# A change to a kernel

A Trainium2 kernel in Tile for eight cores. Each change is traced through the code before it is run; then its result is given, and at the end why.

## The inputs

From the reference program:

~~~python
D_MODEL = 2048
BATCH = 1
SEQ = 256
DEPTH = 1
HEAD_DIM = 128
A_HEADS = 4
MOBA_BLOCK = 256
MOBA_TOPK = 3
MOBA_Q_CHUNK = 64
B_HEADS = 4
FOX_Q_BLOCK = 128
CONV_CH = 512
CONV_WIDTH = 31
D_Q_HEADS = 8
D_KV_HEADS = 2
D_HEAD_DIM = 64
WINDOW = 128
N_BUCKETS = 32
MAX_DISTANCE = 1024
N_BIAS_HEADS = A_HEADS + D_Q_HEADS
N_BRANCHES = 4
D_FF = -(-8 * D_MODEL // (3 * 256)) * 256
RMS_EPS = 1e-6
LN_EPS = 1e-5
A_W = A_HEADS * HEAD_DIM
B_W = B_HEADS * HEAD_DIM
D_QW = D_Q_HEADS * D_HEAD_DIM
D_KVW = D_KV_HEADS * D_HEAD_DIM
IN_SPLITS = (A_W, A_W, A_W, B_W, B_W, B_W, B_HEADS, 2 * CONV_CH, D_QW, D_KVW, D_KVW, N_BRANCHES * D_MODEL)
IN_OFFSETS = tuple(int(v) for v in np.cumsum(IN_SPLITS)[:-1])
IN_W = int(sum(IN_SPLITS))
kernel_name = 'hybrid_gated_moba_fox_conformer_swa'
_drawn_inputs = setup_float32
def setup_float32(seed: int = 0) -> dict:
    key = jax.random.key(0)
    ks = jax.random.split(key, 24)
    d = D_MODEL
    return {
        'x': _normal(ks[0], (BATCH, SEQ, d), 1.0),
        'c': _normal(ks[1], (BATCH, d), 1.0),
        'rel_bias': _normal(ks[2], (N_BUCKETS, N_BIAS_HEADS), 0.5),
        'w_mod': _normal(ks[3], (DEPTH, d, 6 * d), 0.5 * d ** -0.5),
        'b_mod': _normal(ks[4], (DEPTH, 6 * d), 0.02),
        'mix_norm_pre': 1.0 + _normal(ks[5], (DEPTH, d), 0.05),
        'mix_norm_post': 1.0 + _normal(ks[6], (DEPTH, d), 0.05),
        'w_in': _normal(ks[7], (DEPTH, d, IN_W), d ** -0.5),
        'fox_bias': jax.random.uniform(ks[8], (DEPTH, B_HEADS), jnp.float32, minval=1.0, maxval=4.0),
        'conv_w': _normal(ks[9], (DEPTH, CONV_WIDTH, CONV_CH), CONV_WIDTH ** -0.5),
        'conv_b': _normal(ks[10], (DEPTH, CONV_CH), 0.02),
        'conv_ln_g': 1.0 + _normal(ks[11], (DEPTH, CONV_CH), 0.05),
        'conv_ln_b': _normal(ks[12], (DEPTH, CONV_CH), 0.02),
        'sinks': _normal(ks[13], (DEPTH, D_Q_HEADS), 1.0),
        'w_branch_a': _normal(ks[14], (DEPTH, A_W, d), A_W ** -0.5),
        'w_branch_b': _normal(ks[15], (DEPTH, B_W, d), B_W ** -0.5),
        'w_branch_c': _normal(ks[16], (DEPTH, CONV_CH, d), CONV_CH ** -0.5),
        'w_branch_d': _normal(ks[17], (DEPTH, D_QW, d), D_QW ** -0.5),
        'w_out': _normal(ks[18], (DEPTH, d, d), d ** -0.5),
        'ffn_norm_pre': 1.0 + _normal(ks[19], (DEPTH, d), 0.05),
        'ffn_norm_post': 1.0 + _normal(ks[20], (DEPTH, d), 0.05),
        'w_ffn_gate': _normal(ks[21], (DEPTH, d, D_FF), d ** -0.5),
        'w_ffn_up': _normal(ks[22], (DEPTH, d, D_FF), d ** -0.5),
        'w_ffn_down': _normal(ks[23], (DEPTH, D_FF, d), D_FF ** -0.5),
    }
def setup_float32(seed=0):
    import zlib
    import numpy as np
    out = dict(_drawn_inputs(seed))
    spreads = {}
    factors = {'mix_norm_pre': 3.018,
     'mix_norm_post': 3.629,
     'conv_b': 7.81,
     'conv_ln_g': 5.115,
     'conv_ln_b': 27.658,
     'sinks': 22.089,
     'ffn_norm_pre': 2.962,
     'ffn_norm_post': 4.12}
    for name, (base, spread) in spreads.items():
        noise = np.random.default_rng([zlib.crc32(name.encode()), seed]).standard_normal(out[name].shape)
        drawn = base * np.exp(spread * noise) if base else spread * noise
        out[name] = __import__('jax').numpy.asarray(drawn.astype(out[name].dtype))
    for name, factor in factors.items():
        out[name] = (out[name] * factor).astype(out[name].dtype)
    return out
def setup_inputs():
    return {k: jnp.asarray(v).astype(jnp.bfloat16) for k, v in setup_float32(0).items()}
~~~

## The kernel

This version passes the check below. Parts that the changes do not touch are left out, as marked.

~~~python
import math
from concourse import mybir, bass, masks
BF = mybir.dt.bfloat16
F32 = mybir.dt.float32
AF = mybir.ActivationFunctionType
OP = mybir.AluOpType
AX = mybir.AxisListType
ET = mybir.EngineType
AXES = ("core_a", "core_b", "hbm")
G8 = [list(range(8))]
NEG = -1.0e30
D = 2048
FF = 704
OFF_BF = 3072
# ... lines 15 to 23 left out
def input_shard_spec():
    col = (None, None, AXES)
    row = (None, AXES, None)
    return {
        "w_branch_a": col, "w_branch_b": col, "w_branch_c": col, "w_branch_d": col,
        "w_out": row, "w_ffn_gate": col, "w_ffn_up": col, "w_ffn_down": row,
# ... lines 30 to 34 left out
def kernel(tc, ins, outs):
    nc = tc.nc
    out = outs[0]
    V, S, T, P, SP = nc.vector, nc.scalar, nc.tensor, nc.gpsimd, nc.sync
    pid = nc.partition_id()
    grp = pid // 4
    hh = pid % 4
    w_in = ins["w_in"]
    with tc.sbuf_pool(name="sb", bufs=1) as sb, tc.psum_pool(name="ps", bufs=8) as pp, \
# ... lines 44 to 49 left out
        def warm(n):
            w = bank("warm")
            for _ in range(n):
                T.matmul(w[:, 0:256], lhsT=ones[:], rhs=tri[:], start=True, stop=True)
        def wload(out_, in_, depth=4):
            i = SP.dma_start(out=out_, in_=in_, allow_slow_non_contiguous=True)
            if len(chain) >= depth:
                tc.add_manual_dep(i.ins, chain[-depth].name,
                                  mybir.DependencyInfo(mybir.DependencyClass.Sync, mybir.DependencyReason.DATA), reason="depth")
            chain.append(i.ins)
        def hold(ap):
            V.memset(ap, 0.0)
        def exchange(name, dst, src, pats):
            with tc.collective(replica_groups=G8, shared_outs=list(dst), sems=1, stream=name) as cc:
                (r,) = cc.sems
                tot = 0
                for d, s, kw in zip(dst, src, pats):
                    tot += cc.remote_dma_broadcast_einops(d, s, remote_sem=r, **kw)
                cc.wait_inc(r, tot, acquire=list(dst))
        AG = dict(repeat="R p f -> S p R f")
        def modw(sec, q):
            return ins["w_mod"][0, 1024 * q:1024 * q + 1024, bass.ds(pid * 256 + sec * 2048, 256)].rearrange("(c p) f -> p c f", p=128)
        def modw4(sec, q):
            return ins["w_mod"][0, 512 * q:512 * q + 512, bass.ds(pid * 256 + sec * 2048, 256)].rearrange("(c p) f -> p c f", p=128)
        def small(out_, in_):
            SP.dma_start(out=out_, in_=in_, allow_slow_non_contiguous=True)
# ... lines 76 to 79 left out
        foxb = sb.tile([128, 1], BF, name="foxb")
        sink = sb.tile([128, 1], BF, name="sink")
        lnv = sb.tile([128, 2, 4], BF, name="lnv")
        m1 = [sb.tile([128, 8, 512], BF, name=f"m1{i}", tag="m8", bufs=3) for i in range(2)]
        x_sb = sb.tile([128, 2, D], BF, name="x_sb", tag="xA")
        vrow = [(0, "mix_norm_pre"), (2, "mix_norm_post"), (4, "ffn_norm_pre"), (6, "ffn_norm_post")]
        def vload(i, nm):
            small(v1[i:i + 2], ins[nm][0, :].rearrange("(k p) -> k p", p=128))
        wload(x_sb[:, 0], ins["x"][0, 0:128, :])
        small(v0[:], ins["c"][0, :].rearrange("(k p) -> k p", p=128))
        wload(m1[0][:, :, 0:256], modw(0, 0))
        wload(m1[0][:, :, 256:512], modw(1, 0), depth=3)
        vload(*vrow[0])
        small(v1[8:20], ins["b_mod"][0, :].rearrange("(s r) -> s r", s=6)[:, bass.ds(pid * 256, 256)].rearrange("s (k p) -> s k p", p=128))
        wload(x_sb[:, 1], ins["x"][0, 128:256, :], depth=3)
        vload(*vrow[1])
        vload(*vrow[2])
        vload(*vrow[3])
# ... lines 98 to 104 stand in the diff
            if q == 2:
                small(rel[:, :, 0:1], ins["rel_bias"][:, bass.ds(hh, 1)].unsqueeze(0))
# ... lines 107 to 113 stand in the diff
            if q == 1:
                small(sink[:], ins["sinks"][0:1, 0:1].to_broadcast([128, 1]))
# ... lines 116 to 123 stand in the diff
        V.memset(mhalf[:], -0.5)
        ones = sb.tile([128, 128], BF, name="ones")
        V.memset(ones[:], 1.0)
        ones32 = sb.tile([128, 128], F32, name="ones32")
        V.memset(ones32[:], 1.0)
        tri = sb.tile([128, 256], BF, name="tri")
        V.memset(tri[:], -1.0)
        P.affine_select(out=tri[:], in_=tri[:], pattern=[[1, 256]], compare_op=OP.is_ge, fill=0.0, base=0, channel_multiplier=-1)
# ... lines 132 to 135 left out
        V.tensor_copy(out=flb[:], in_=flagt[:, bass.ds(pid, 1)])
        fla = sb.tile([128, 1], F32, name="fla")
        V.tensor_scalar(out=fla[:], in0=flb[:], scalar1=-1.0, scalar2=1.0, op0=OP.mult, op1=OP.add)
# ... lines 139 to 142 left out
        junk1 = sb.tile([128, 1], F32, name="junk1")
        S.activation(out=junk1[:], in_=mhalf[:, 0:1], func=AF.Tanh)
        def mod_cols(psum, n, lhs):
            for k in range(16):
                for b in range(n):
                    T.matmul(psum[:, b:b + 1], lhsT=lhs(k, b), rhs=ca[:, k:k + 1], start=k == 0 and b == 0, stop=k == 15 and b == n - 1)
# ... lines 149 to 151 left out
        xn = sb.tile([128, 2, D], BF, name="xn", tag="xB")
# ... lines 153 to 157 left out
        def mod1_mm(q, sec):
            for k in range(8 * q, 8 * q + 8):
                for b in (2 * sec, 2 * sec + 1):
                    T.matmul(mps[:, b:b + 1], lhsT=m1[q][:, k % 8, 128 * b:128 * b + 128], rhs=ca[:, k:k + 1],
# ... lines 162 to 166 left out
        def norm1_r(h):
            V.tensor_scalar(out=rst[:, h:h + 1], in0=ssq[:, h, 0:1], scalar1=ssq[:, h, 1:2], scalar2=1.0 / D, op0=OP.add, op1=OP.mult)
            V.tensor_scalar(out=rst[:, h:h + 1], in0=rst[:, h:h + 1], scalar1=1e-6, scalar2=None, op0=OP.add)
            P.tensor_tensor(out=rst[:, h:h + 1], in0=rst[:, h:h + 1], in1=mhalf[:, 0:1], op=OP.pow)
            V.tensor_scalar(out=xn[:, h], in0=x_sb[:, h], scalar1=rst[:, h:h + 1], scalar2=None, op0=OP.mult)
        def norm1_t(h):
            for k in range(16):
                T.transpose(tps(k)[:, h * 128:h * 128 + 128], xn[:, h, 128 * k:128 * k + 128], ident[:])
        norm1_sq(0)
        vcp = bank16("vcp")
        T.transpose(vcp[:, 0:16], v0[:], ident[0:16, 0:16])
        vc = sb.tile([128, 36], F32, name="vc")
        V.tensor_copy(out=vc[:, 0:16], in_=vcp[:, 0:16])
        cth = sb.tile([128, 16], F32, name="cth")
        S.activation(out=cth[:], in_=vc[:, 0:16], func=AF.Tanh, scale=0.5)
        ca = sb.tile([128, 16], BF, name="ca")
        ch = sb.tile([128, 16], F32, name="ch")
        V.tensor_scalar(out=ch[:], in0=vc[:, 0:16], scalar1=0.5, scalar2=None, op0=OP.mult)
        V.scalar_tensor_tensor(out=ca[:], in0=cth[:], scalar=1.0, in1=ch[:], op0=OP.add, op1=OP.mult)
        norm1_r(0)
        s16 = sb.tile([128, 16], F32, name="s16")
        V.tensor_reduce(out=s16[:], in_=ident[:].rearrange("p (r t) -> p t r", t=16), axis=AX.X, op=OP.add)
# ... lines 189 to 192 left out
        for u in range(2):
            V.tensor_copy(out=sel[:, u, 16 * u:16 * u + 16], in_=s16[:])
            V.tensor_copy(out=selx[:, u, 16 * u:16 * u + 16], in_=ident[:, bass.ds(pid * 16, 16)])
        selp = sb.tile([128, 64], BF, name="selp")
        V.tensor_copy(out=selp[:], in_=ident[:, bass.ds((pid % 2) * 64, 64)])
        selg = sb.tile([128, 64], BF, name="selg")
        V.tensor_copy(out=selg[:], in_=ident[:, bass.ds(grp * 64, 64)])
# ... lines 200 to 203 left out
        T.transpose(vcp1[:, 0:20], v1[:], ident[0:20, 0:20])
        V.tensor_copy(out=vc[:, 16:36], in_=vcp1[:, 0:20])
# ... lines 206 to 208 left out
        V.tensor_copy(out=mgv[:, 2:4], in_=vc[:, 16:18])
        V.tensor_copy(out=mbv[:, 0:2], in_=vc[:, 24:26])
        V.scalar_tensor_tensor(out=mbv[:, 2:4], in0=vc[:, 26:28], scalar=1.0, in1=vc[:, 16:18], op0=OP.add, op1=OP.mult)
# ... lines 212 to 217 left out
        V.tensor_tensor(out=mcs[:], in0=mps[:, 0:4], in1=mgv[:], op=OP.mult)
        V.tensor_tensor(out=mcs[:], in0=mcs[:], in1=mbv[:], op=OP.add)
        exchange("m", [modc[:]], [mcs[:]], [AG])
        norm1_t(1)
        warm(8)
        hT = sb.tile([128, 16, 256], BF, name="hT", tag="H")
        KO = (0, 10, 1, 11, 2, 3, 12, 4, 5, 13, 6, 14, 7, 8, 15, 9)
        for k in KO:
            R, b = k // 2, k % 2
            if k >= 10:
                S.activation(out=hT[:, k], in_=tps(k), func=AF.Identity, scale=modc[:, R, 2 + b:3 + b], bias=modc[:, R, b:b + 1])
            else:
                V.tensor_scalar(out=hT[:, k], in0=tps(k), scalar1=modc[:, R, 2 + b:3 + b], scalar2=modc[:, R, b:b + 1], op0=OP.mult, op1=OP.add)
# ... lines 231 to 237 stand in the diff
            V.tensor_copy(out=rv[:, k, 255:271], in_=relf[:, k, 0:16])
            for b, st in starts.items():
                if st >= lim or b < 16:
                    continue
                en = min([s for s in starts.values() if s > st] + [lim])
                V.tensor_copy(out=rv[:, k, 255 + st:255 + en], in_=relf[:, k, b:b + 1].to_broadcast([1, en - st]))
        SP.dma_start(out=rvd[:, :].unsqueeze(0), in_=rv[:])
        wg = []
        for q in range(4):
            t = sb.tile([128, 4, 1408], BF, name=f"wg{q}", tag="W4", bufs=4)
            for br in range(4):
                wload(t[:, :, 256 * br:256 * br + 256],
                      w_in[0, 512 * q:512 * q + 512, bass.ds(pid * 256 + OFF_GL + 2048 * br, 256)].rearrange("(c p) f -> p c f", p=128))
            wg.append(t)
# ... lines 252 to 292 stand in the diff
        V.tensor_scalar(out=v2c[:], in0=v2p[:, 0:32], scalar1=0.5, scalar2=None, op0=OP.mult)
        cvb = sb.tile([128, 1], F32, name="cvb")
        V.tensor_copy(out=cvb[:], in_=v2p[:, 31:32])
        lnh = sb.tile([128, 8], F32, name="lnh")
        V.tensor_scalar(out=lnh[:], in0=lnv[:].rearrange("p i c -> p (i c)"), scalar1=0.5, scalar2=None, op0=OP.mult)
        dgc = sb.tile([128, 31, 128], BF, name="dgc", tag="dg")
        def diag(a, b):
# ... lines 300 to 308 stand in the diff
        Lh = sb.tile([128, 2, 2, 128], BF, name="Lh")
# ... lines 310 to 316 stand in the diff
            S.activation(out=abs_[:, bass.ds(grp * 4 + (i + 4 - hh) % 4, 1)], in_=p_ab[:, 0:256].unsqueeze(1), func=AF.Copy)
        proj_ab(0)
# ... lines 319 to 325 stand in the diff
        V.scalar_tensor_tensor(out=hp[64:128, 0:158], in0=th[:, 98:256], scalar=1.0, in1=p_ag[0:64, 98:256], op0=OP.add, op1=OP.mult)
# ... lines 327 to 337 stand in the diff
        V.tensor_copy(out=dkT[:], in_=p_dv[0:64, 256:512])
        dvv = sb.tile([128, 2, 64], BF, name="dvv")
        V.tensor_copy(out=dvv[:].rearrange("p h f -> p (h f)"), in_=p_dv[:, 0:128])
# ... lines 341 to 347 stand in the diff
        V.tensor_scalar(out=nsink[:], in0=sink[:], scalar1=-1.0, scalar2=None, op0=OP.mult)
        ident32 = sb.tile([128, 128], F32, name="ident32")
        V.tensor_copy(out=ident32[:], in_=ident[:])
        gsum = sb.tile([128, 8, 16], F32, name="gsum")
        V.tensor_scalar(out=gsum[:], in0=s16[:].unsqueeze(1).to_broadcast([128, 8, 16]), scalar1=1.0 / D, scalar2=None, op0=OP.mult)
        gp = [[bank(f"gp{h}{i}") for i in range(2)] for h in range(2)]
        def gates(h, q, brs=range(4)):
            for br in brs:
                for b in range(2):
                    dst = gp[h][br // 2][:, 256 * (br % 2) + 128 * b:256 * (br % 2) + 128 * b + 128]
                    for k in range(4 * q, 4 * q + 4):
                        T.matmul(dst, lhsT=wg[q][:, k % 4, 256 * br + 128 * b:256 * br + 128 * b + 128], rhs=hT[:, k, 128 * h:128 * h + 128],
# ... lines 360 to 363 left out
        class Att:
            def __init__(s, nm, q, k, vv, tk, is_b, dst, dh, scale):
                s.nm, s.q, s.k, s.vv, s.tk, s.is_b, s.dst, s.dh, s.scale = nm, q, k, vv, tk, is_b, dst, dh, scale
            def scores(s):
                s.sp = sp = bank(s.nm + "s")
                T.matmul(sp[:, 0:128], lhsT=s.q(0), rhs=s.k(0, 128), start=True, stop=not s.is_b)
                if s.is_b:
                    for i in range(2):
                        T.matmul(sp[:, 0:128], lhsT=Lh[:, 0, i], rhs=tri[:, 0:128], start=False, stop=i == 1)
                T.matmul(sp[:, 128:384], lhsT=s.q(1), rhs=s.k(0, 256), start=True, stop=not s.is_b)
                if s.is_b:
                    for i in range(2):
                        T.matmul(sp[:, 128:384], lhsT=Lh[:, 0, i], rhs=tri[:, 0:256], start=False, stop=False)
                    for i in range(2):
                        T.matmul(sp[:, 256:384], lhsT=Lh[:, 1, i], rhs=tri[:, 0:128], start=False, stop=i == 1)
            def softmax(s):
                nm, sp, tk = s.nm, s.sp, s.tk
                ls = sb.tile([128, 384], F32, name=nm + "ls", tag="ls")
                V.scalar_tensor_tensor(out=ls[:, 0:128], in0=sp[:, 0:128], scalar=s.scale, in1=toep[:, tk, 127::-1], op0=OP.mult, op1=OP.add)
                V.scalar_tensor_tensor(out=ls[:, 128:384], in0=sp[:, 128:384], scalar=s.scale, in1=toep[:, tk, ::-1], op0=OP.mult, op1=OP.add)
                nm_ = sb.tile([128, 2], F32, name=nm + "nm")
                V.tensor_reduce(out=nm_[:, 0:1], in_=ls[:, 0:128], axis=AX.X, op=OP.max, negate=True)
                V.tensor_reduce(out=nm_[:, 1:2], in_=ls[:, 128:384], axis=AX.X, op=OP.max, negate=True)
# ... lines 387 to 390 left out
                S.activation(out=pe[:, 0:128], in_=ls[:, 0:128], func=AF.Exp, bias=nm_[:, 0:1], accum_out=rs[:, 0:1])
                S.activation(out=pe[:, 128:384], in_=ls[:, 128:384], func=AF.Exp, bias=nm_[:, 1:2], accum_out=rs[:, 1:2])
                if not s.is_b:
                    es = sb.tile([128, 2], F32, name=nm + "es")
                    S.activation(out=es[:], in_=nm_[:], func=AF.Exp, bias=sink32[:])
                    V.tensor_tensor(out=rs[:], in0=rs[:], in1=es[:], op=OP.add)
# ... lines 397 to 400 left out
            def transpose(s, act=False):
                pt = bank16(s.nm + "pt")
                for i in range(3):
                    T.transpose(pt[:, 128 * i:128 * i + 128], s.pn[:, 128 * i:128 * i + 128], ident[:])
                s.pts = sb.tile([128, 384], BF, name=s.nm + "pts")
                if act:
                    S.activation(out=s.pts[:], in_=pt[:, 0:384], func=AF.Copy)
                else:
                    V.tensor_copy(out=s.pts[:], in_=pt[:, 0:384])
            def pv(s):
                op = bank(s.nm + "o")
                T.matmul(op[0:s.dh, 0:256], lhsT=s.vv[:, 0], rhs=s.pts[:, 0:256], start=True, stop=False)
                T.matmul(op[0:s.dh, 128:256], lhsT=s.vv[:, 1], rhs=s.pts[:, 256:384], start=False, stop=True)
                S.activation(out=s.dst, in_=op[0:s.dh, 0:256], func=AF.Copy)
        jq = grp * 4 + (hh + 1) // 4
        jk = grp * 4 + 1 + hh // 2
        jv = grp * 4 + 3 - (4 - hh) // 4
        vv = sb.tile([128, 2, 128], BF, name="vv")
        att_d = Att("d", lambda h: dqT[:, 128 * h:128 * h + 128], lambda a, b: dkT[:, a:b], dvv, 1, False, d_o[:], 64, 1.0)
        att_b = Att("b", lambda h: abr[:, bass.ds(jq, 1), 128 * h:128 * h + 128], lambda a, b: abr[:, bass.ds(jk, 1), a:b],
                    vv, 0, True, ab_o[:], 128, 1.0 / SQD)
        p_c = bank("p_c")
        for w in range(31):
            T.matmul(p_c[:, 0:128], lhsT=dgc[:, w], rhs=hp[:, w:w + 128], start=w == 0, stop=w == 30)
        S.activation(out=c_o[:, 0:128], in_=p_c[0:64, 0:128], func=AF.Identity, bias=cvb[0:64])
        S.activation(out=c_o[:, 128:256], in_=p_c[64:128, 0:128], func=AF.Identity, bias=cvb[64:128])
        cg = sb.tile([128, 4, 256], BF, name="cg")
        exchange("c", [cg[:]], [c_o[:]], [dict(repeat="R (p c) f -> S (R p) c f", sizes=dict(p=16))])
# ... lines 429 to 433 left out
        for h in range(2):
            T.transpose(vtp[:, 128 * h:128 * h + 128], abr[:, bass.ds(jv, 1), 128 * h:128 * h + 128], ident[:])
        S.activation(out=vv[:].rearrange("p h f -> p (h f)"), in_=vtp[:, 0:256], func=AF.Copy)
# ... lines 437 to 440 left out
        dg = sb.tile([128, 4, 256], BF, name="dg")
        att_d.pv()
        exchange("d", [dg[:]], [d_o[:]], [dict(repeat="R (p c) f -> S (R p) c f", sizes=dict(p=16))])
# ... lines 444 to 456 left out
        V.tensor_scalar(out=st[:], in0=lnp[:, 0:4], scalar1=1.0 / 512, scalar2=None, op0=OP.mult)
        va = sb.tile([128, 2], F32, name="va")
        V.tensor_tensor(out=va[:], in0=st[:, 0:2], in1=st[:, 0:2], op=OP.mult)
        V.tensor_tensor(out=va[:], in0=st[:, 2:4], in1=va[:], op=OP.subtract)
        V.tensor_scalar(out=va[:], in0=va[:], scalar1=0.0, scalar2=1e-5, op0=OP.max, op1=OP.add)
        P.tensor_tensor(out=va[:], in0=va[:], in1=mhalf[:], op=OP.pow)
        nb = sb.tile([128, 2], F32, name="nb")
        V.tensor_tensor(out=nb[:], in0=st[:, 0:2], in1=va[:], op=OP.mult)
# ... lines 465 to 498 left out
        S.activation(out=xo[:].rearrange("p h f -> p (h f)"), in_=xop[:], func=AF.Copy)
# ... lines 500 to 503 left out
        ms = [sb.tile([128, 8, 512], BF, name=f"ms{i}", tag="m8", bufs=3) for i in range(2)]
# ... lines 505 to 508 left out
        for q in range(4):
            t = sb.tile([128, 4, 1408], BF, name=f"wgu{q}", tag="W4", bufs=4)
            SP.dma_start(out=t[:, :, 704:768], in_=ins["w_ffn_up"][0, 512 * q:512 * q + 512, 640:704].rearrange("(c p) f -> p c f", p=128), allow_slow_non_contiguous=True)
            for k in range(4):
                for nm, o, a, n in (("w_ffn_gate", 0, 0, 704), ("w_ffn_up", 768, 0, 640)):
                    wload(t[:, k, o:o + n], ins[nm][0, 512 * q + 128 * k:512 * q + 128 * k + 128, a:a + n], depth=5)
            wgu.append(t)
        h2g = sb.tile([128, 2, 8, 256], BF, name="h2g", tag="m8", bufs=3)
        P.memset(h2g[0:1, 0, 0, 0:1], 0.0)
        mf = sb.tile([128, 16, 256], BF, name="mf", tag="m8", bufs=3)
        wdn = sb.tile([128, 6, D], BF, name="wdn", tag="Q")
        for u in range(2):
            cs = slice(1024 * u, 1024 * u + 1024)
            for i in range(5):
                wload(wdn[:, i, cs], ins["w_ffn_down"][0, 128 * i:128 * i + 128, cs])
            wload(wdn[0:64, 5, cs], ins["w_ffn_down"][0, 640:704, cs])
            if u == 0:
                for q in range(4):
                    wload(mf[:, 4 * q:4 * q + 4], modw4(5, q))
        yT = sb.tile([128, 2, 2, 128], BF, name="yT")
        ysum = [sb.tile([128, 256], F32, name=f"ys{h}", tag="ys", bufs=2) for h in range(2)]
        srcs = [(0, wa, lambda c: abg[:, c]), (1, wb, lambda c: abg[:, 4 + c]), (3, wd, lambda c: dg[:, c]), (2, wc, lambda c: yc[:, c])]
        bps = {}
        def branch(i, h):
            branch_mm(i, h)
            branch_v(i, h)
        def branch_mm(i, h):
            br, w, fn = srcs[i]
            bp = bps[i, h] = bank(f"br{br}{h}")
            for b in range(2):
                for c in range(4):
                    T.matmul(bp[:, 128 * b:128 * b + 128], lhsT=w[:, c, 128 * b:128 * b + 128], rhs=fn(c)[:, 128 * h:128 * h + 128], start=c == 0, stop=c == 3)
        def branch_v(i, h):
            br = srcs[i][0]
            ys = ysum[h]
            bpv = bps[i, h][:, 0:256].rearrange("p (b t) -> p b t", b=2)
            if i == 0:
                V.scalar_tensor_tensor(out=ys[:].rearrange("p (b t) -> p b t", b=2), in0=gt[:, h, br // 2, 256 * (br % 2):256 * (br % 2) + 256].rearrange("p (b t) -> p b t", b=2), scalar=1.0, in1=bpv, op0=OP.add, op1=OP.mult)
            else:
                yt = sb.tile([128, 256], F32, name=f"yt{h}{i}", tag="yt", bufs=2)
                V.scalar_tensor_tensor(out=yt[:].rearrange("p (b t) -> p b t", b=2), in0=gt[:, h, br // 2, 256 * (br % 2):256 * (br % 2) + 256].rearrange("p (b t) -> p b t", b=2), scalar=1.0, in1=bpv, op0=OP.add, op1=OP.mult)
                V.tensor_tensor(out=ys[:] if i < 3 else yT[:, h].rearrange("p b t -> p (b t)"), in0=ys[:], in1=yt[:], op=OP.add)
        part_w = {}
        def project(nm, h, lhs, w, nk, klast, scale, pieces=1, hook=None):
            part, rcv = part_w[nm]
            w512 = 2048 // pieces
            for c in range(4):
# ... lines 556 to 558 left out
                for k in range(nk):
                    kp = klast if k == nk - 1 else 128
                    T.matmul(o[:], lhsT=lhs(k)[0:kp], rhs=w[0:kp, k, 512 * c:512 * c + 512], start=k == 0, stop=k == nk - 1)
                if c % 2 == 0:
                    S.activation(out=part[:, h, 512 * c:512 * c + 512], in_=o[:], func=AF.Copy, scale=scale)
                else:
                    V.tensor_scalar(out=part[:, h, 512 * c:512 * c + 512], in0=o[:], scalar1=scale, scalar2=None, op0=OP.mult)
                if (512 * c + 512) % w512 == 0:
                    cs = slice(512 * c + 512 - w512, 512 * c + 512)
                    exchange(f"{nm}{h}{c}", [rcv[:, h, cs]], [part[:, h, cs]], [dict(rearrange="R (S t) f -> S (R t) f")])
        def reduce_part(nm, h):
            rcv = part_w[nm][1]
            red = bank(f"{nm}red{h}")
            for c in range(4):
                for u in range(2):
                    T.matmul(red[32 * c:32 * c + 32, 0:256], lhsT=sel[:, u], rhs=rcv[:, h, 512 * c + 256 * u:512 * c + 256 * u + 256], start=u == 0, stop=u == 1,
                             tile_position=(0, 32 * c))
            return red
        def gate_bc(nm, w, bcol, gcol, gg):
# ... lines 578 to 580 left out
            V.tensor_tensor(out=gc[:], in0=gps[:, 0:2], in1=vc[:, bcol:bcol + 2], op=OP.add)
            V.tensor_tensor(out=gc[:], in0=gc[:], in1=vc[:, gcol:gcol + 2], op=OP.mult)
            exchange(nm, [gg[:]], [gc[:]], [AG])
            return gg
        def gate_rows(nm, gg):
            gb = sb.tile([128, 2, 8, 16], F32, name=nm + "b", tag="gb")
            for b in range(2):
                V.tensor_copy(out=gb[:, b], in_=gg[:, :, b:b + 1].to_broadcast([128, 8, 16]))
            bp = bank(nm + "bp")
            for b in range(2):
                T.matmul(bp[:, 128 * b:128 * b + 128], lhsT=gb[:, b].rearrange("p c t -> p (c t)"), rhs=ident32[:], start=True, stop=True)
            bc = sb.tile([128, 256], F32, name=nm + "bc")
            S.activation(out=bc[:], in_=bp[:, 0:256], func=AF.Copy)
# ... lines 594 to 596 left out
        ggf = sb.tile([128, 8, 2], F32, name="ggf")
        part_w["o"] = (sb.tile([128, 2, D], BF, name="opart", tag="xA"), sb.tile([128, 2, D], BF, name="orcv", tag="xB"))
        hold(part_w["o"][1][0:1, 0, 0:1])
        for i in range(3):
            branch(i, 0)
        hold(ggm[0:1, 0, 0:1])
        branch(3, 0)
        lnorm_a(1)
        gates(1, 1, (0, 1))
# ... lines 606 to 611 stand in the diff
        hF = sb.tile([128, 2, 16, 128], BF, name="hF", tag="dg")
        h2t = {}
        modf = sb.tile([128, 8, 4], F32, name="modf")
        hold(modf[0:1, 0, 0:1])
        msb = []
        def mod_ffn_mm(a, b):
            if not msb:
                msb.append(bank("msp"))
            for k in range(a, b):
                for j in range(4):
                    T.matmul(msb[0][:, j:j + 1], lhsT=ms[k // 8][:, k % 8, 128 * j:128 * j + 128], rhs=ca[:, k:k + 1], start=k == 0 and j == 0, stop=k == 15 and j == 3)
        def mod_ffn():
# ... lines 624 to 626 left out
            V.tensor_tensor(out=fcs[:, 0:2], in0=msp[:, 0:2], in1=vc[:, 30:32], op=OP.add)
            V.tensor_tensor(out=fct[:], in0=msp[:, 2:4], in1=vc[:, 32:34], op=OP.add)
            V.scalar_tensor_tensor(out=fcs[:, 2:4], in0=fct[:], scalar=1.0, in1=vc[:, 20:22], op0=OP.add, op1=OP.mult)
            exchange("mf", [modf[:]], [fcs[:]], [AG])
        tts = {}
        mst = {}
        def mid(h):
            red = reduce_part("o", h)
            ss = sst[:, h]
            jk = sb.tile([128, 256], BF, name=f"jk{h}", tag="junk", bufs=2)
            jk2 = sb.tile([128, 256], BF, name=f"jk2{h}", tag="junk2")
            tt = sb.tile([128, 256], F32, name=f"tt{h}", tag="tt")
            V.tensor_tensor(out=tt[:], in0=red[:, 0:256], in1=bcm[:], op=OP.mult)
            S.activation(out=jk[:], in_=red[:, 0:256], func=AF.Square, accum_out=ss[:, 0:1])
            S.activation(out=jk[:], in_=tt[:], func=AF.Square, accum_out=ss[:, 1:2])
            V.scalar_tensor_tensor(out=jk2[:], in0=tt[:], scalar=2.0, in1=xo[:, h], op0=OP.mult, op1=OP.mult, accum_out=ss[:, 2:3])
            tts[h] = tt
        def midb(h):
            ss, tt = sst[:, h], tts[h]
            if h == 1:
                hold(h2g[0:1, 1, 0, 0:1])
            tot = bank(f"tot{h}")
            T.matmul(tot[:, 0:4], lhsT=gsum[:].rearrange("p c q -> p (c q)"), rhs=ss, start=True, stop=True)
            ts = sb.tile([128, 4], F32, name=f"ts{h}")
            r1 = sb.tile([128, 1], F32, name=f"r1{h}")
            r2 = sb.tile([128, 1], F32, name=f"r2{h}")
            V.tensor_scalar(out=r1[:], in0=tot[:, 0:1], scalar1=1e-6, scalar2=None, op0=OP.add)
            P.tensor_tensor(out=r1[:], in0=r1[:], in1=mhalf[:, 0:1], op=OP.pow)
            V.tensor_copy(out=ts[:], in_=tot[:, 0:4])
            mst[h] = (ts, r1, r2)
        def midc(h):
            ts, r1, r2 = mst[h]
            V.scalar_tensor_tensor(out=r2[:], in0=ts[:, 1:2], scalar=r1[:], in1=ts[:, 2:3], op0=OP.mult, op1=OP.add)
            V.scalar_tensor_tensor(out=r2[:], in0=r2[:], scalar=r1[:], in1=ts[:, 3:4], op0=OP.mult, op1=OP.add)
            V.tensor_scalar(out=r2[:], in0=r2[:], scalar1=0.0, scalar2=1e-6, op0=OP.max, op1=OP.add)
            P.tensor_tensor(out=r2[:], in0=r2[:], in1=mhalf[:, 0:1], op=OP.pow)
            V.scalar_tensor_tensor(out=x1[:, h], in0=tts[h][:], scalar=r1[:], in1=xo[:, h], op0=OP.mult, op1=OP.add)
# ... lines 664 to 670 stand in the diff
            h2p = bank16(f"h2p{h}")
# ... lines 672 to 678 stand in the diff
        mid(0)
        gates(1, 3, (0, 1))
        S.activation(out=gt[:, 1, 0], in_=gp[1][0][:], func=AF.Tanh, scale=0.5)
        midb(0)
        branch(0, 1)
        midc(0)
        branch(1, 1)
# ... lines 686 to 697 stand in the diff
        def scale_in(h):
            hv = h2g[:, h].rearrange("p r (b c t) -> p c b r t", b=2, c=8)
            for k in range(16):
                c, b = k // 2, k % 2
                dst = hF[:, h, k].rearrange("p (r t) -> p r t", r=8)
                if k % 8 in (0, 3, 6):
                    S.activation(out=dst, in_=hv[:, c, b], func=AF.Identity, scale=modf[:, c, 2 + b:3 + b], bias=modf[:, c, b:b + 1])
                else:
                    V.tensor_scalar(out=dst, in0=hv[:, c, b], scalar1=modf[:, c, 2 + b:3 + b], scalar2=modf[:, c, b:b + 1], op0=OP.mult, op1=OP.add)
        FO = [128 * i for i in range(4)] + [768 + 128 * i for i in range(4)] + [512, 1280, 640]
        fps = [None, None]
        def gate_up(h, q, hook=None):
            if fps[h] is None:
                fps[h] = [bank(f"fp{h}{i}") for i in range(3)]
            for k in range(4):
                if hook:
                    hook(k)
                for blk in range(11):
                    T.matmul(fps[h][blk // 4][:, 128 * (blk % 4):128 * (blk % 4) + 128], lhsT=wgu[q][:, k, FO[blk]:FO[blk] + 128], rhs=hF[:, h, 4 * q + k],
                             start=(q == 0 and k == 0 and blk in (0, 4, 8)), stop=(q == 3 and k == 3 and blk in (3, 7, 10)))
        def swiglu(h, fp):
            ft = sb.tile([128, 4, 128], F32, name=f"ft{h}", tag="t4a")
            ft4 = sb.tile([128, 128], F32, name=f"ft4{h}", tag="ft4")
            ft5 = sb.tile([64, 128], F32, name=f"ft5{h}", tag="ft5")
            S.activation(out=ft[:].rearrange("p b t -> p (b t)"), in_=fp[0][:], func=AF.Tanh, scale=0.5)
            S.activation(out=ft4[:], in_=fp[2][:, 0:128], func=AF.Tanh, scale=0.5)
            S.activation(out=ft5[:], in_=fp[2][0:64, 256:384], func=AF.Tanh, scale=0.5)
            ftf = ft[:].rearrange("p b t -> p (b t)")
            V.scalar_tensor_tensor(out=ftf, in0=ftf, scalar=1.0, in1=fp[0][:], op0=OP.add, op1=OP.mult)
            V.scalar_tensor_tensor(out=actT[:, h, 0:4].rearrange("p b t -> p (b t)"), in0=ftf, scalar=0.5, in1=fp[1][:], op0=OP.mult, op1=OP.mult)
            V.scalar_tensor_tensor(out=ft4[:], in0=ft4[:], scalar=1.0, in1=fp[2][:, 0:128], op0=OP.add, op1=OP.mult)
            V.scalar_tensor_tensor(out=actT[:, h, 4], in0=ft4[:], scalar=0.5, in1=fp[2][:, 128:256], op0=OP.mult, op1=OP.mult)
            V.scalar_tensor_tensor(out=ft5[:], in0=ft5[:], scalar=1.0, in1=fp[2][0:64, 256:384], op0=OP.add, op1=OP.mult)
            V.scalar_tensor_tensor(out=actT[0:64, h, 5], in0=ft5[:], scalar=0.5, in1=fp[2][64:128, 256:384], op0=OP.mult, op1=OP.mult)
# ... lines 732 to 747 stand in the diff
        gate_up(1, 3)
        bcf = gate_rows("gfr", ggf)
        swiglu(1, fps[1])
        project("f", 0, lambda k: actT[:, 0, k], wdn, 6, 128, 1.0)
        og = sb.tile([128, 2, D], BF, name="og", tag="dg")
        fred = {}
        def final_a(h, red):
            ft = sb.tile([128, 256], F32, name=f"fo{h}", tag="ys", bufs=2)
            junk = sb.tile([128, 256], BF, name=f"fj{h}", tag="junk", bufs=2)
# ... lines 757 to 760 left out
        def final_b(h, parts):
            ft, s1 = fred[h]
            tot = bank(f"ftot{h}")
            T.matmul(tot[:, 0:1], lhsT=gsum[:].rearrange("p c q -> p (c q)"), rhs=s1[:], start=True, stop=True)
            r = sb.tile([128, 1], F32, name=f"fr{h}")
            V.tensor_scalar(out=r[:], in0=tot[:, 0:1], scalar1=1e-6, scalar2=None, op0=OP.add)
            P.tensor_tensor(out=r[:], in0=r[:], in1=mhalf[:, 0:1], op=OP.pow)
            ob = sb.tile([128, 256], BF, name=f"ob{h}")
            V.scalar_tensor_tensor(out=ob[:], in0=ft[:], scalar=r[:], in1=x1[:, h], op0=OP.mult, op1=OP.add)
            n = 8 // parts
            for i in range(parts):
                exchange(f"og{h}{i}", [og[:, h, 256 * n * i:256 * n * i + 256 * n].rearrange("p (c f) -> p c f", c=n)], [ob[16 * n * i:16 * n * i + 16 * n]],
                         [dict(repeat="R (c t) f -> S (R t) c f", sizes=dict(t=16))])
# ... lines 774 to 779 left out
        project("f", 1, lambda k: actT[:, 1, k], wdn, 6, 128, 1.0, pieces=2, hook=fhook)
        final_a(1, reduce_part("f", 1))
        final_b(1, 2)
~~~

## The check

Each version is built for the chip and then run in the instruction-level simulator with its race detector on. The run must end, and the outputs must be finite and agree with the reference within bounds. A version can fail by a data race, a semaphore race, a deadlock, NaN or inf, wrong values, a read of memory that it has not written, or a refusal by the build. The simulator fills memory that was never written with NaN and refuses most reads of bytes that still belong to an earlier tile. Tile gives a tile its slot at its first write; tiles of one tag take their slots in the order in which the code first writes them, while other ready work may be reordered; a deadlock over slots is found when the kernel is built. The race detector takes semaphore waits and drains, with what follows from them, as order. Queue order serves between TensorE's matmuls and transposes, except in the row-tile case below; on another engine it does not order a compute instruction's write after an earlier compute instruction's read, whatever the distance. It also counts as data races, when nothing orders them, two engines on one PSUM bank and 32-partition quadrant, reads included; two matmuls from different row tiles of one tiling mode into one bank and quadrant; and two Pool instructions in which different Q7 cores both read or both write the same 16 partitions, the cores being counted from each operand's start partition. A wait on an engine's compute instruction covers its earlier compute instructions. Most reads of SBUF or PSUM bytes last written under another tensor's name are refused, padding included.

## Change 1, to the kernel above

~~~diff
--- before.py
+++ after.py
@@ -98,7 +98,7 @@
         wload(m1[1][:, :, 0:256], modw(0, 1), depth=3)
         wload(m1[1][:, :, 256:512], modw(1, 1), depth=3)
         wq = sb.tile([128, 16, 640], BF, name="wq", tag="Q")
-        wbf = sb.tile([128, 16, 1], BF, name="wbf")
+        wbf = sb.tile([128, 2, 4], BF, name="wbf")
         xoff = pid * 256 + OFF_CU - ((pid + 1) // 8) * 256
         for q in range(4):
             wload(wq[:, 4 * q:4 * q + 4, 0:256], w_in[0, 512 * q:512 * q + 512, bass.ds(xoff, 256)].rearrange("(c p) f -> p c f", p=128), depth=3)
@@ -107,7 +107,7 @@
                 small(rel[:, :, 1:2], ins["rel_bias"][:, bass.ds(pid + 4, 1)].unsqueeze(0))
         small(v2[0:31].rearrange("w (i c) -> w i c", i=2), ins["conv_w"][0].unsqueeze(1).to_broadcast([31, 2, 64]))
         small(v2[31:32].rearrange("w (i c) -> w i c", i=2), ins["conv_b"][0:1, :].unsqueeze(1).to_broadcast([1, 2, 64]))
-        wload(wbf[:], w_in[0, :, bass.ds(hh + OFF_BF, 1)].rearrange("(c p) f -> p c f", p=128))
+        small(wbf[:], w_in[0, bass.ds(pid * 256, 256), OFF_BF:OFF_BF + 4].rearrange("(c p) f -> p c f", p=128))
         small(foxb[:], ins["fox_bias"][0:1, bass.ds(hh, 1)].to_broadcast([128, 1]))
         for q in range(4):
             wload(wq[:, 4 * q:4 * q + 4, 256:640], w_in[0, 512 * q:512 * q + 512, bass.ds(pid * 384, 384)].rearrange("(c p) f -> p c f", p=128), depth=3)
@@ -116,8 +116,8 @@
                 small(lnv[:, 0], ins["conv_ln_g"][0, :].rearrange("(q c) -> q c", c=4))
             if q == 2:
                 small(lnv[:, 1], ins["conv_ln_b"][0, :].rearrange("(q c) -> q c", c=4))
-        rvd = nc.dram_tensor("rvd", [2, 512], F32)
-        toep = sb.tile([128, 2, 256], F32, name="toep", tag="toep")
+        rvd = nc.dram_tensor("rvd", [2, 512], BF)
+        toep = sb.tile([128, 2, 256], BF, name="toep")
         ident = sb.tile([128, 128], BF, name="ident")
         masks.make_identity(nc, ident[:])
         mhalf = sb.tile([128, 2], F32, name="mhalf")
@@ -231,7 +231,7 @@
         relf = sb.tile([1, 2, 32], F32, name="relf")
         V.tensor_copy(out=relf[:], in_=rel[:].rearrange("o b k -> o k b"))
         V.tensor_scalar(out=relf[:, 0], in0=relf[:, 0], scalar1=fla[0:1, :], scalar2=None, op0=OP.mult)
-        rv = sb.tile([1, 2, 512], F32, name="rv", tag="t4a")
+        rv = sb.tile([1, 2, 512], BF, name="rv", tag="t4a")
         P.memset(rv[:], NEG)
         starts = _bucket_starts()
         for k, lim in ((0, 256), (1, 128)):
@@ -252,41 +252,25 @@
             if q == 0:
                 for k in range(2):
                     SP.dma_start(out=toep[:, k], in_=bass.AP(rvd, 512 * k + 128, [[1, 128], [1, 256]]))
-        wa, wb, wc, wd = [sb.tile([128, 4, 256], BF, name=f"w{n}") for n in "abcd"]
-        wload(wa[:], ins["w_branch_a"][0].rearrange("(c p) f -> p c f", p=128))
-        wload(wb[:], ins["w_branch_b"][0].rearrange("(c p) f -> p c f", p=128))
-        wload(wd[:], ins["w_branch_d"][0].rearrange("(q c) f -> q c f", c=4))
-        wload(wc[:], ins["w_branch_c"][0].rearrange("(q c) f -> q c f", c=4))
-        wo = sb.tile([128, 2, D], BF, name="wo", tag="wo")
-        for u in range(2):
-            for q in range(2):
-                wload(wo[:, q, 1024 * u:1024 * u + 1024], ins["w_out"][0, 128 * q:128 * q + 128, 1024 * u:1024 * u + 1024])
-        mg = sb.tile([128, 16, 256], BF, name="mg", tag="m8", bufs=3)
-        for q in range(4):
-            wload(mg[:, 4 * q:4 * q + 4], modw4(2, q))
-        xs = sb.tile([128, 2, 256], BF, name="xs")
+        xs = sb.tile([128, 2, 2, 2, 256], BF, name="xs", tag="wo")
         def proj(dst, o):
             for j, k in enumerate(KO):
-                T.matmul(dst[:, 0:256], lhsT=wq[:, k, o:o + 128], rhs=hT[:, k], start=j == 0, stop=j == 15)
+                T.matmul(dst[:, 0:256], lhsT=wq[:, k, o:o + 128] if isinstance(o, int) else wq[:, k, o], rhs=hT[:, k], start=j == 0, stop=j == 15)
         p_x = [bank("p_x0"), bank("p_x1")]
         zp = bank("zp")
-        proj(p_x[0], 0)
+        proj(p_x[0], bass.ds((pid // 7) * 128, 128))
         for h in range(2):
-            for k in range(16):
-                T.matmul(zp[:, h:h + 1], lhsT=hT[:, k, 128 * h:128 * h + 128], rhs=wbf[:, k], start=k == 0, stop=k == 15)
-        proj(p_x[1], 128)
-        S.activation(out=xs[:, 0], in_=p_x[0][:, 0:256], func=AF.Copy)
-        S.activation(out=xs[:, 1], in_=p_x[1][:, 0:256], func=AF.Copy)
+            for k in range(2):
+                T.matmul(zp[:, 4 * h:4 * h + 4], lhsT=hT[:, bass.ds(pid * 2 + k, 1), 128 * h:128 * h + 128], rhs=wbf[:, k], start=k == 0, stop=k == 1)
+        proj(p_x[1], bass.ds((pid // 7 - pid // 6 + 1) * 128, 128))
+        for b in range(2):
+            for a in range(2):
+                S.activation(out=xs[:, a, b], in_=p_x[b][:, 0:256].unsqueeze(1).to_broadcast([128, 2, 256]), func=AF.Copy)
+        zs = sb.tile([128, 8], F32, name="zs")
+        V.tensor_copy(out=zs[:], in_=zp[:, 0:8])
+        zg = sb.tile([128, 8, 2, 4], F32, name="zg")
+        exchange("z", [zg[:].rearrange("p r h k -> p r (h k)")], [zs[:]], [AG])
         z = sb.tile([128, 2], F32, name="z")
-        V.tensor_scalar(out=z[:], in0=zp[:, 0:2], scalar1=foxb[:], scalar2=None, op0=OP.add)
-        za = sb.tile([128, 2], F32, name="za")
-        V.tensor_scalar(out=za[:], in0=z[:], scalar1=-1.0, scalar2=None, op0=OP.mult)
-        V.tensor_tensor(out=za[:], in0=z[:], in1=za[:], op=OP.min)
-        ez = sb.tile([128, 2], F32, name="ez")
-        S.activation(out=ez[:], in_=za[:], func=AF.Exp)
-        lz = sb.tile([128, 2], F32, name="lz")
-        S.activation(out=lz[:], in_=ez[:], func=AF.Ln, bias=1.0)
-        S.activation(out=junk1[:], in_=mhalf[:, 0:1], func=AF.Tanh)
         v2p = bank16("v2p")
         T.transpose(v2p[:, 0:32], v2[:], ident[0:32, 0:32])
         v2c = sb.tile([128, 32], F32, name="v2c")
@@ -300,9 +284,32 @@
             for w in range(a, b):
                 V.tensor_scalar(out=dgc[:, w], in0=ident[:], scalar1=v2c[:, w:w + 1], scalar2=None, op0=OP.mult)
         diag(0, 6)
-        xg = sb.tile([128, 8, 512], BF, name="xg", tag="xB")
-        exchange("x", [xg[:]], [xs[:].rearrange("p b t -> p (b t)")], [AG])
-        xgv = xg[:].rearrange("p r (b t) -> p (r b) t", b=2)
+        xgv = sb.tile([128, 8, 256], BF, name="xg", tag="xB")
+        exchange("x", [xgv[:]], [xs[:].rearrange("p a b c t -> p (a b c) t")], [dict(rearrange="R p S f -> S p R f")])
+        wa, wb, wc, wd = [sb.tile([128, 4, 256], BF, name=f"w{n}") for n in "abcd"]
+        wload(wa[:], ins["w_branch_a"][0].rearrange("(c p) f -> p c f", p=128))
+        wload(wb[:], ins["w_branch_b"][0].rearrange("(c p) f -> p c f", p=128))
+        wload(wd[:], ins["w_branch_d"][0].rearrange("(q c) f -> q c f", c=4))
+        wload(wc[:], ins["w_branch_c"][0].rearrange("(q c) f -> q c f", c=4))
+        wo = sb.tile([128, 2, D], BF, name="wo", tag="wo")
+        for u in range(2):
+            for q in range(2):
+                wload(wo[:, q, 1024 * u:1024 * u + 1024], ins["w_out"][0, 128 * q:128 * q + 128, 1024 * u:1024 * u + 1024])
+        mg = sb.tile([128, 16, 256], BF, name="mg", tag="m8", bufs=3)
+        for q in range(4):
+            wload(mg[:, 4 * q:4 * q + 4], modw4(2, q))
+        diag(6, 16)
+        V.tensor_reduce(out=z[:].unsqueeze(2), in_=zg[:, :, :, bass.ds(hh, 1)].rearrange("p r h k -> p h (k r)"), axis=AX.X, op=OP.add)
+        V.tensor_scalar(out=z[:], in0=z[:], scalar1=foxb[:], scalar2=None, op0=OP.add)
+        za = sb.tile([128, 2], F32, name="za")
+        V.tensor_scalar(out=za[:], in0=z[:], scalar1=-1.0, scalar2=None, op0=OP.mult)
+        V.tensor_tensor(out=za[:], in0=z[:], in1=za[:], op=OP.min)
+        ez = sb.tile([128, 2], F32, name="ez")
+        S.activation(out=ez[:], in_=za[:], func=AF.Exp)
+        lz = sb.tile([128, 2], F32, name="lz")
+        S.activation(out=lz[:], in_=ez[:], func=AF.Ln, bias=1.0)
+        S.activation(out=junk1[:], in_=mhalf[:, 0:1], func=AF.Tanh)
+        diag(16, 24)
         lf = sb.tile([128, 2], F32, name="lf")
         V.scalar_tensor_tensor(out=lf[:], in0=z[:], scalar=0.0, in1=lz[:], op0=OP.min, op1=OP.subtract)
         V.tensor_scalar(out=lf[:], in0=lf[:], scalar1=flb[:], scalar2=SQD, op0=OP.mult, op1=OP.mult)
@@ -310,7 +317,6 @@
         for h in range(2):
             V.tensor_scalar(out=Lh[:, h, 0], in0=ones[:], scalar1=lf[:, h:h + 1], scalar2=None, op0=OP.mult)
             V.scalar_tensor_tensor(out=Lh[:, h, 1], in0=ones[:], scalar=lf[:, h:h + 1], in1=Lh[:, h, 0], op0=OP.mult, op1=OP.subtract)
-        diag(6, 22)
         def proj_ab(i):
             p_ab = bank(f"p_ab{i}")
             proj(p_ab, 256 + 128 * i)
@@ -319,7 +325,7 @@
         proj_ab(1)
         p_ag = bank("p_ag")
         for i in range(2):
-            T.matmul(p_ag[0:64, 256 * i:256 * i + 256], lhsT=selp[:], rhs=xgv[:, bass.ds(pid // 2 + 4 * i, 1)], start=True, stop=True)
+            T.matmul(p_ag[0:64, 256 * i:256 * i + 256], lhsT=selp[:], rhs=xgv[:, bass.ds(grp + 2 * i, 1)], start=True, stop=True)
         th = sb.tile([64, 256], F32, name="th", tag="yt", bufs=2)
         S.activation(out=th[:], in_=p_ag[0:64, 256:512], func=AF.Tanh, scale=0.5)
         V.scalar_tensor_tensor(out=hp[0:64, 30:158], in0=th[:, 0:128], scalar=1.0, in1=p_ag[0:64, 0:128], op0=OP.add, op1=OP.mult)
@@ -327,11 +333,11 @@
         abg = sb.tile([128, 8, 256], BF, name="abg")
         hold(abg[0:1, 0, 0:1])
         p_d = bank("p_d")
-        T.matmul(p_d[0:64, 0:256], lhsT=selp[:], rhs=xgv[:, bass.ds(pid // 2 + 8, 1)], start=True, stop=True)
+        T.matmul(p_d[0:64, 0:256], lhsT=selp[:], rhs=xgv[:, bass.ds(grp + 4, 1)], start=True, stop=True)
         p_dv = bank("p_dv")
-        T.matmul(p_dv[0:64, 256:512], lhsT=selg[:], rhs=xgv[:, 12], start=True, stop=True)
+        T.matmul(p_dv[0:64, 256:512], lhsT=selg[:], rhs=xgv[:, 6], start=True, stop=True)
         for h in range(2):
-            T.matmul(p_dv[:, 64 * h:64 * h + 64], lhsT=xgv[:, 13, 128 * h:128 * h + 128], rhs=selg[:], start=True, stop=True)
+            T.matmul(p_dv[:, 64 * h:64 * h + 64], lhsT=xgv[:, 7, 128 * h:128 * h + 128], rhs=selg[:], start=True, stop=True)
         dqT = sb.tile([64, 256], BF, name="dqT")
         dkT = sb.tile([64, 256], BF, name="dkT")
         S.activation(out=dqT[:], in_=p_d[0:64, 0:256], func=AF.Copy, scale=0.125)
@@ -341,7 +347,7 @@
         proj_ab(2)
         abr = sb.tile([128, 8, 256], BF, name="abr")
         exchange("abq", [abr[:]], [abs_[:]], [dict(rearrange="R p S f -> S p R f")])
-        diag(22, 31)
+        diag(24, 31)
         sink32 = sb.tile([128, 1], F32, name="sink32")
         V.tensor_copy(out=sink32[:], in_=sink[:])
         nsink = sb.tile([128, 1], F32, name="nsink")
@@ -606,6 +612,7 @@
         project("o", 0, lambda k: yT[:, 0, k], wo, 2, 128, 0.5)
         gate_bc("gm", mg, 28, 18, ggm)
         lnorm_b(1)
+        V.memset(wdn[64:128, 5], 0.0)
         gates(1, 1, (2, 3))
         gates(1, 2)
         x1 = sb.tile([128, 2, 256], F32, name="x1")
@@ -664,7 +671,7 @@
         def midd(h):
             ts, r1, r2 = mst[h]
             h2 = sb.tile([128, 256], BF, name=f"h2{h}")
-            V.tensor_scalar(out=h2[:], in0=x1[:, h], scalar1=r2[:], scalar2=None, op0=OP.mult)
+            S.activation(out=h2[:], in_=x1[:, h], func=AF.Copy, scale=r2[:])
             h2t[h] = h2
         def mid2(h):
             h2 = h2t[h]
@@ -672,7 +679,7 @@
             for m in range(2):
                 T.transpose(h2p[:, 128 * m:128 * m + 128], h2[:, 128 * m:128 * m + 128], ident[:])
             h2s = sb.tile([128, 256], BF, name=f"h2s{h}")
-            V.tensor_copy(out=h2s[:], in_=h2p[:, 0:256])
+            S.activation(out=h2s[:], in_=h2p[:, 0:256], func=AF.Copy)
             exchange(f"h2{h}", [h2g[:, h]], [h2s[:]], [AG])
         mod_ffn_mm(0, 8)
         bcm = gate_rows("gmr", ggm)
@@ -686,12 +693,14 @@
         midd(0)
         gates(1, 3, (2, 3))
         S.activation(out=gt[:, 1, 1], in_=gp[1][1][:], func=AF.Tanh, scale=0.5)
+        branch_mm(2, 1)
+        branch_mm(3, 1)
+        mid2(0)
         mod_ffn_mm(8, 16)
-        mid2(0)
+        hold(part_w["o"][1][0:1, 1, 0:1])
+        branch_v(2, 1)
+        branch_v(3, 1)
         mod_ffn()
-        hold(part_w["o"][1][0:1, 1, 0:1])
-        branch(2, 1)
-        branch(3, 1)
         project("o", 1, lambda k: yT[:, 1, k], wo, 2, 128, 0.5)
         actT = sb.tile([128, 2, 6, 128], BF, name="actT")
         V.memset(actT[64:128, :, 5], 0.0)
@@ -732,16 +741,15 @@
         def at(k, fn):
             return lambda i: fn() if i == k else None
         scale_in(0)
-        V.memset(wdn[64:128, 5], 0.0)
-        gate_up(0, 0, at(3, lambda: mid(1)))
-        gate_up(0, 1, at(1, lambda: (midb(1), midc(1), midd(1))))
-        gate_up(0, 2, at(0, lambda: mid2(1)))
+        gate_up(0, 0)
+        gate_up(0, 1, at(1, lambda: mid(1)))
+        gate_up(0, 2, at(0, lambda: (midb(1), midc(1), midd(1))))
+        gate_up(0, 3, at(0, lambda: mid2(1)))
         scale_in(1)
-        gate_up(1, 0)
-        gate_up(0, 3)
         swiglu(0, fps[0])
         part_w["f"] = (sb.tile([128, 2, D], BF, name="fpart", tag="xA"), sb.tile([128, 2, D], BF, name="frcv", tag="wo"))
         hold(ggf[0:1, 0, 0:1])
+        gate_up(1, 0)
         gate_up(1, 1)
         gate_up(1, 2)
         gate_bc("gf", mf, 34, 22, ggf)
~~~

### Trace

**Step 1. The hunks in order.**
- `wbf` becomes `[128,2,4]`. Its load goes from `wload` (column `hh + OFF_BF`, all rows) to `small` (256 rows from `pid*256`, four columns), so it leaves `chain`.
- `rvd`, `toep` and `rv` go from F32 to BF. `toep` loses its `tag=` argument and `rv` keeps "t4a".
- The branch weights, `wo` and `mg` move after exchange "x". `xs` becomes `[128,2,2,2,256]` with tag "wo". `proj` takes register slices. `zp` holds eight columns, and exchange "z" is new.
- `xg` becomes `[128,8,256]`, and its pattern goes from AG to a scatter. The forget-gate block moves later. `diag` is split anew, and the `xgv` indices change.
- `V.memset(wdn[64:128, 5], 0.0)` moves up. `h2` and `h2s` move to ScalarE.
- `branch(2,1)` and `branch(3,1)` are split around `mid2(0)`, and a hold moves.
- The half-0 `gate_up` calls all come before `scale_in(1)`, and the hooks shift.

**Step 2. Forget-gate partial sums: do all contraction rows appear once?**
Core r loads rows 256r to 256r+255, split `(c p)`, so chunk c holds rows 256r+128c. The matmul pairs `wbf[:, k]` with `hT[:, bass.ds(pid * 2 + k, 1), ...]`. Core 0 takes chunks 0 and 1, core 3 takes 6 and 7, core 7 takes 14 and 15. `hT` has 16 chunks, so this stays in bounds and covers each chunk once.

The output `zp[:, 4*h:4*h+4]` is four heads wide, matching the rhs `[128,4]`. For h=0, k=0 starts and k=1 stops; then h=1 starts. Its `first_mm` clears the bank's bits, but the Trainium skill's PSUM page says bits are cleared and data is kept, and group 0 is already closed. The sums survive.

`zs` is the F32 copy `(h k)`. AG places core R's eight values at `zg[:, R]`, so `zg[p,r,h,k]` is right. The reduce fixes k at `hh` and folds r into X. Its input is `[128,2,8]`, and its output `z[:].unsqueeze(2)` is `[128,2,1]` in F32. The k in `(k r)` has size one, so r's stride of 8 elements describes the merged axis. Each core then adds its own `foxb` once, after the sum, as required.

**Step 3. The block exchange: does every core get the block it needs?**
`xs[:, a, b]` is `[128,2,256]`, filled from `p_x[b]` with a zero step over c. Destination S is 4a+2b+c, so core S receives block b=(S//2)%2 from each R.

Previously the conv value block was pid//2, and block j lived on core j//2 at b=j%2. That gives R=pid//4=`grp` and b=(pid//2)%2. Core 0 takes R=0, b=0; core 3 takes R=0, b=1; core 7 takes R=1, b=1, which is block 3. The gate block 4+pid//2 gives R=`grp + 2`. The query block 8+pid//2 gives R=`grp + 4`. All agree with the new indices.

Blocks 12 and 13 were both on core 6, and each receiver now gets only one of that core's two. Is one of them lost?
- `xoff` subtracts 256 on core 7, so cores 6 and 7 hold the same two blocks.
- Core 6: `pid // 7` is 0, giving offset 0; the second offset is (0-1+1)*128=0. Both banks hold block 12.
- Core 7: offset 128, then (1-1+1)*128=128. Both banks hold block 13.
- Cores 0 to 5: offsets 0 and 128.

So `xgv[:, 6]` is the key and `xgv[:, 7]` the value for every receiver. The indices 6 and 7 close it.

**Step 4. Register slices.**
Even a loose interval for `pid // 7 - pid // 6 + 1` is 0 to 2, so the offset is at most 256 and the end 384, inside 640. The lhsT stays `[128,128]`. Division by 6 and 7 is new: the printed code divides only by powers of two. The Trainium skill does not say which register divisions exist, so this remains a residual doubt.

**Step 5. Tag "wo" and the moved loads: a cycle?**
The order of first writes is `xs`, `wo`, `frcv`. The `wo` loads on SP wait until exchange "x" has read `xs`. That exchange needs `p_x`, hence `wq` and `hT`, all loaded earlier. Later wloads queue behind through `chain`, but nothing before "x" needs them. `xs` is 4096 bytes in an 8192-byte slot. `mg` is still third of tag "m8", before `ms`. No cycle forms.

`xg` follows `xn` in "xB" as before, now with 4096 bytes. The shape `p (a b c) t` is `[128,8,256]`, the same as `abs_` under the same pattern.

**Step 6. BF bias table: rounding?**
`rel_bias` arrives as bfloat16, and `fla` is one minus a flag, used as a mask. If the flag is 0 or 1 the product is exact in BF; the line that fills `flagt` is left out. -1e30 lies in BF's range. The offset `512 * k + 128` counts elements and remains right for `[2,512]`. For k=1 the last read is 640+127+255=1022, under 1024. Reading `toep` as `in1` beside F32 PSUM leaves one PSUM input. Other users of tag "toep" are not printed.

**Step 7. `diag` coverage.**
0-6, 6-16, 16-24 and 24-31 give all 31 taps before `p_c`. `lf` reads `z` and `lz`, which both still come before it.

**Step 8. `wdn` memset.**
The loads write `wdn[0:64, 5]`; the memset writes partitions 64 to 127. The loads precede it in code, so slot "Q" follows `wq`, whose last reader, `proj_ab(2)`, comes far earlier. `project("f", ...)` with klast 128 still reads zeros there.

**Step 9. ScalarE moves.**
`h2` is Copy with `scale=r2[:]`, a `[128,1]` F32 pointer. The ScalarE page gives scale as an immediate or a per-partition pointer, and no bias pointer is passed. `h2s` reads bf16 PSUM, which that engine may do, and writes SBUF.

**Step 10. Branch split and holds.**
`branch_mm(2,1)` and `branch_mm(3,1)` keep two banks; `msp` and `h2p0` add two, well below eight. `gt[:, 1, 1]` is written by the Tanh above, before `branch_v`. The additions into `ys` keep order 0,1,2,3, so i=3 still writes `yT`. The hold on `orcv` half 1 remains before `project("o", 1, ...)`.

**Step 11. `gate_up` order.**
`fps[0]` takes three banks. `mid(1)` at q=1 adds one, `midb(1)` at q=2 one, `mid2(1)` at q=3 one; each is evacuated by V or S without needing `fps[0]`. Start is at q=0, k=0 and stop at q=3, k=3, both still in sequence. `scale_in(1)` follows the `h21` exchange, and `gate_up(1,0)` follows `scale_in(1)`. `h2t[1]` and `tts[1]` are set before use. This needs fewer live banks than before.

**Step 12. Space.**
`toep` and `xs` shrink; `zg` adds 256 bytes, `zs` 32. The net is a reduction.

**Step 13. Weighing.**
No fault was followed to a failure. The riskiest new access is the single-block exchange; it closes on `xgv[:, 6]` and `xgv[:, 7]` together with the offsets in `proj`. What remains is builder refusal of the division by 7 or of the `(k r)` view. The forecast is that the version passes.

Verdict before the run: it passes the check (chance of passing: 80 in 100).

### Result

The version passed the check.

## Why change 1 passed

A near version deadlocked:

~~~text
concourse.bass_interp.DeadlockException: Deadlock detected!
Tile dg_793 (needed by I-799, InstRemoteDMABroadcastHostgenTriggerAnt from kernel.py::63) is waiting for a slot of tag 'dg' (without tag= or offset=, a tile's tag is its name) of pool 'sb' (bufs=1); all of that tag's slots are held by dgc_498.
Tile xs_437 (needed by I-477, InstActivation from kernel.py::280) is waiting for a slot of tag 'wo' of pool 'sb' (bufs=1); all of that tag's slots are held by wo_427.
Tile h2g_1025 (needed by I-1026, InstMemset from kernel.py::523) is waiting for a slot of tag 'm8' of pool 'sb' (bufs=3); all of that tag's slots are held by mg_432, ms0_975, ms1_976.
[cut]
~~~

From that version to this one:

~~~diff
--- before.py
+++ after.py
@@ -253,16 +253,4 @@
                 for k in range(2):
                     SP.dma_start(out=toep[:, k], in_=bass.AP(rvd, 512 * k + 128, [[1, 128], [1, 256]]))
-        wa, wb, wc, wd = [sb.tile([128, 4, 256], BF, name=f"w{n}") for n in "abcd"]
-        wload(wa[:], ins["w_branch_a"][0].rearrange("(c p) f -> p c f", p=128))
-        wload(wb[:], ins["w_branch_b"][0].rearrange("(c p) f -> p c f", p=128))
-        wload(wd[:], ins["w_branch_d"][0].rearrange("(q c) f -> q c f", c=4))
-        wload(wc[:], ins["w_branch_c"][0].rearrange("(q c) f -> q c f", c=4))
-        wo = sb.tile([128, 2, D], BF, name="wo", tag="wo")
-        for u in range(2):
-            for q in range(2):
-                wload(wo[:, q, 1024 * u:1024 * u + 1024], ins["w_out"][0, 128 * q:128 * q + 128, 1024 * u:1024 * u + 1024])
-        mg = sb.tile([128, 16, 256], BF, name="mg", tag="m8", bufs=3)
-        for q in range(4):
-            wload(mg[:, 4 * q:4 * q + 4], modw4(2, q))
         xs = sb.tile([128, 2, 2, 2, 256], BF, name="xs", tag="wo")
         def proj(dst, o):
@@ -299,4 +287,16 @@
         xgv = sb.tile([128, 8, 256], BF, name="xg", tag="xB")
         exchange("x", [xgv[:]], [xs[:].rearrange("p a b c t -> p (a b c) t")], [dict(rearrange="R p S f -> S p R f")])
+        wa, wb, wc, wd = [sb.tile([128, 4, 256], BF, name=f"w{n}") for n in "abcd"]
+        wload(wa[:], ins["w_branch_a"][0].rearrange("(c p) f -> p c f", p=128))
+        wload(wb[:], ins["w_branch_b"][0].rearrange("(c p) f -> p c f", p=128))
+        wload(wd[:], ins["w_branch_d"][0].rearrange("(q c) f -> q c f", c=4))
+        wload(wc[:], ins["w_branch_c"][0].rearrange("(q c) f -> q c f", c=4))
+        wo = sb.tile([128, 2, D], BF, name="wo", tag="wo")
+        for u in range(2):
+            for q in range(2):
+                wload(wo[:, q, 1024 * u:1024 * u + 1024], ins["w_out"][0, 128 * q:128 * q + 128, 1024 * u:1024 * u + 1024])
+        mg = sb.tile([128, 16, 256], BF, name="mg", tag="m8", bufs=3)
+        for q in range(4):
+            wload(mg[:, 4 * q:4 * q + 4], modw4(2, q))
         diag(6, 16)
         V.tensor_reduce(out=z[:].unsqueeze(2), in_=zg[:, :, :, bass.ds(hh, 1)].rearrange("p r h k -> p h (k r)"), axis=AX.X, op=OP.add)
~~~

The place most easily broken is the slot of tag "wo", which `xs`, `wo` and later `frcv` share. Tile gives a slot at a tile's first write, and tiles of one tag are first written in code order. In this version `xs = sb.tile([128, 2, 2, 2, 256], BF, name="xs", tag="wo")` is filled by the activations, read by `exchange("x", ...)`, and only then do the `wload(wo[:, q, ...])` lines write `wo`. The push that frees `xs` needs the projections and nothing that reads `wo`, so the slot comes free.

The near version has the same lines with the weight loads before `xs`. `wo` then takes the slot first and is released only after its readers, the `project("o", ...)` matmuls. Those need `yT`, built from branches that use `dg`, `yc` and `abg`; `dg` comes from `d_o`, whose attention reads `dqT` and `dkT`, taken from `xgv`, the destination of the exchange that sends `xs`. So `xs` waits for `wo` and `wo` for `xs`. The message names it: "Tile xs_437 ... waiting for a slot of tag 'wo' ... held by wo_427". The entries for `dg_793` and `h2g_1025` are likely consequences. The build found the cycle, so there is no program to reach a chip.

The trace in hindsight. The forecast was right. Step 5 decided it: it lists the first writes as `xs`, `wo`, `frcv` and sees that exchange "x" needs nothing loaded later, which is what the near version breaks. Steps 2 and 3 recount correctly: two chunks per core make 16, and S = 4a+2b+c gives each receiver block (S//2)%2, with 12 and 13 from cores 6 and 7.

Step 11 is loose where it says "This needs fewer live banks than before": half 0 still holds three `fps[0]` banks while each hook adds one at a time. Recounted, before and after both hold three plus one through the hooks; what fell is the later overlap, when `gate_up(1, 0)` ran beside the open `fps[0]`, three plus three. The claim holds for that overlap. Step 12 is false where it says that `xs` shrinks: the tile grows from 1024 to 4096 bytes per partition, and space is saved only because it leaves a slot of its own for the 8192-byte slot of "wo". The saving that step 12 counts for `toep` also assumes that no left-out line keeps the tag "toep" in use.

The run settles the doubts on division by 7 and the `(k r)` view. Steps 6 and 10 lean partly on left-out lines.

To carry over. When a change puts a new tile under a tag with one slot, list the tag's tiles in order of first write and check that each earlier tile's last reader does not depend on a later tile of that tag.
